# A change to a kernel

A Trainium2 kernel in raw Bass. Each change is traced through the code before it is run; then its result is given, and at the end why.

## The inputs

From the reference program:

~~~python
D_MODEL = 1024
BATCH = 1
SEQ = 256
DEPTH = 1
HEAD_DIM = 64
MIX_WIDTH = D_MODEL
A_WIDTH = D_MODEL // 4
A_HEADS = A_WIDTH // HEAD_DIM
A_DK = HEAD_DIM
A_DV = HEAD_DIM
B_WIDTH = D_MODEL // 2
B_BLOCKS = B_WIDTH // HEAD_DIM
B_CONV = 4
LRU_C = 8.0
C_WIDTH = MIX_WIDTH - A_WIDTH - B_WIDTH
C_HEADS = C_WIDTH // HEAD_DIM
C_DV = HEAD_DIM
C_DK = C_DV // 2
C_GATE_RANK = 16
C_GATE_NORM = 16.0
CHUNK = 64
D_FF = 2688
FFN_CONV = 3
EPS = 1e-6
F_FLOOR = 1e-20
IN_SIZES = (A_HEADS * A_DK, A_HEADS * A_DK, A_HEADS * A_DV, A_HEADS * A_DV,
            B_WIDTH, B_WIDTH,
            C_HEADS * C_DK, C_HEADS * C_DK, C_WIDTH, C_WIDTH, C_GATE_RANK)
IN_SPLITS = tuple(int(s) for s in np.cumsum(IN_SIZES)[:-1])
IN_COLS = int(sum(IN_SIZES))
DEPTH_2 = 2
BLK = 128
GRID_W = 64
WIN_HEADS = 4
WIN_KV_HEADS = 2
WINDOW = 128
MLA_HEADS = 4
MLA_Q_RANK = 256
MLA_KV_RANK = 128
MLA_NOPE = 64
MLA_ROPE = 32
MLA_V = 64
AX_HEADS = 4
AX_KV_HEADS = 2
DIFF_HEADS = 4
DIFF_QK = 32
def setup_inputs(seed=0):
    out = dict(first_inputs(seed))
    for name, value in second_inputs(seed + 1).items():
        if name != "x":
            out[name + "_2"] = value
    return out
def setup_inputs(seed=0):
    import zlib
    import numpy as np
    out = dict(_drawn_inputs(seed))
    spreads = {}
    factors = {'hgrn_norm': 3.765,
     'rg_b_a': 8.0,
     'rg_b_x': 4.866,
     'gla_b_gate': 4.128,
     'gla_norm': 3.719,
     'win_sink_2': 8.0,
     'mla_q_norm_2': 8.0,
     'mla_kv_norm_2': 8.0,
     'ax_q_norm_2': 8.0,
     'ax_k_norm_2': 8.0,
     'diff_subln_2': 8.0}
    for name, (base, spread) in spreads.items():
        noise = np.random.default_rng([zlib.crc32(name.encode()), seed]).standard_normal(out[name].shape)
        drawn = base * np.exp(spread * noise) if base else spread * noise
        out[name] = jnp.asarray(drawn.astype(out[name].dtype))
    for name, factor in factors.items():
        out[name] = (out[name] * factor).astype(out[name].dtype)
    return out
~~~

## The kernel

This version passes the check below. Parts that the changes do not touch are left out, as marked.

~~~python
from contextlib import ExitStack
import numpy as np
import concourse.bass as bass
from concourse import mybir
from concourse.alu_op_type import AluOpType as ALU
F32 = mybir.dt.float32
BF16 = mybir.dt.bfloat16
I32 = mybir.dt.int32
F32R = mybir.dt.float32r
ACT = mybir.ActivationFunctionType
X = mybir.AxisListType.X
P = 128
S = 256
M = S // P
D = 1024
KD = D // P
HALF = 512
HD = 64
A_Q, A_F, A_I, A_G, B_X, B_G, C_Q, C_K, C_V, C_G, C_LR = 0, 256, 512, 768, 1024, 1536, 2048, 2176, 2304, 2560, 2816
IN1 = 2832
LR_RANK = 16
# ... lines 22 to 44 left out
WCOLS = 256
# ... lines 46 to 51 left out
FFN_TILES = [FT1] + [FT2] * (2 * LAYERS)
BY_TOKENS = 2
# ... lines 54 to 60 stand in the diff
for _l in range(LAYERS):
    CHUNKS += [("ffn", 1 + 2 * _l, j) for j in range(FT2)]
    CHUNKS += [("in2", _l, j) for j in range(len(IN2_CHUNKS))] + [("out2", _l, j) for j in range(4)]
    CHUNKS += [("ffn", 2 + 2 * _l, j) for j in range(FT2)]
CHUNK_NO = {c: i for i, c in enumerate(CHUNKS)}
# ... lines 66 to 109 left out
class Signal:
    def __init__(self, sem):
        self.sem, self.n, self.at, self.counted = sem, 0, {}, False
    def one(self, event=None, by=1):
        self.n += by
        self.at[event] = self.n
        return by
    def dma(self, event=None):
        return self.one(event, 16)
# ... lines 119 to 123 left out
def program(nc, A, C, out):
    ctx = ExitStack()
    with ctx:
        def sb(name, shape, dt=F32):
            return ctx.enter_context(nc.sbuf_tensor(name, shape, dt))
        bank = [ctx.enter_context(nc.psum_tensor(f"bank{i}", [P, HALF], F32)) for i in range(8)]
        signals = []
        def signal(name):
            signals.append(Signal(ctx.enter_context(nc.semaphore(name))))
            return signals[-1]
# ... lines 134 to 137 left out
        bias_loaded = signal("biases_loaded")
        norm_rows_loaded, gains_loaded = signal("norm_rows_loaded"), signal("layer_gains_loaded")
# ... lines 140 to 145 stand in the diff
        gate_done, up_done, down_done, sum_done = (signal(n) for n in ("gate_done", "up_done", "down_done", "ffn_sum_done"))
        gate_side, gate_summed, up_side = signal("gate_side_copied"), signal("gate_summed"), signal("up_side_copied")
# ... lines 148 to 157 left out
        t_copied_v, t_copied_a = signal("features_copied_vector"), signal("features_copied_scalar")
        tok_copied_a = signal("tokens_copied_scalar")
# ... lines 160 to 183 left out
        hi_gu = [sb(f"hi_gu{i}", [P, KD * WCOLS], F32R) for i in range(2)]
        lo_gu = [sb(f"lo_gu{i}", [P, KD * WCOLS], F32R) for i in range(2)]
        st_dn = [sb(f"st_dn{i}", [P, D]) for i in range(2)]
# ... lines 187 to 189 left out
        xTh, xTl = xT[:, :, 0, :], xT[:, :, 1, :]
# ... lines 191 to 198 left out
        hi_dn = [over(f"hi_dn{i}", D, (at_down, at_proj)[i // 2] + 4 * D * (i % 2)) for i in range(RING)]
        lo_dn = [over(f"lo_dn{i}", D, (at_down, at_proj)[i // 2] + 4 * (KD * WCOLS + D * (i % 2))) for i in range(RING)]
# ... lines 201 to 261 left out
        lr, wup = c(S), c(P)
# ... lines 263 to 267 left out
        wab = [t_[:, :, :].rearrange("p a b -> p (a b)").rearrange("p (b j) -> p b j", b=4) for t_ in (nonlin, act32)]
# ... lines 269 to 297 left out
        SCALE_A, SCALE_B, SCALE_C, SCALE_D = HD ** -0.5, (NOPE + ROPE) ** -0.5, HD ** -0.5, 32 ** -0.5
        gv, at = {}, 0
# ... lines 300 to 305 stand in the diff
        mq = n[:, :, 0:384].rearrange("p m (h d) -> p m h d", d=96)
        mkk = n[:, :, 384:768].rearrange("p m (h d) -> p m h d", d=96)
# ... lines 308 to 330 left out
        def high_of(c):
            return (hi_out2 if third_place(c) else hi_out3) if outside_ring(c) else hi_gu[c % 2]
        def low_of(c):
# ... lines 334 to 341 stand in the diff
        def cols_view(t_, c):
            return t_[:, :].rearrange("p (k n) -> p k n", k=KD)[:, :, 0:width_of(c)]
        def pair_view(t_, c):
            return t_[:, :].rearrange("p (w k n) -> p w k n", w=2, k=KD)
        def split_view(t_, c):
            return t_[:, :] if width_of(c) == WCOLS else cols_view(t_, c)
        def split_views(tensors, c):
            kind, _, j = CHUNKS[c]
            heads = {2: 2, 6: 4, 7: 4}.get(j) if kind == "in2" else None
            if heads is None:
                return [tuple(split_view(t_, c) for t_ in tensors)]
            staged = tensors[0][:, :].rearrange("p (k a b d) -> p b k a d", k=KD, a=heads, b=2)
            kept = [t_[:, :].rearrange("p (k b a d) -> p b k a d", k=KD, a=heads, b=2) for t_ in tensors[1:]]
            return [(staged[:, b], *(t_[:, b] for t_ in kept)) for b in range(2)]
        def cols_source(c, c0, width):
            kind, st, j = CHUNKS[c]
            w = {"t": A["w_in"][0], "tok": A["w_in"][0], "out": A["w_out"][0], "in2": A["w_in_2"][st], "out2": A["w_out_2"][st]}[kind]
            return w[:, c0:c0 + width].rearrange("(k p) n -> p k n", p=P)
        def pieces_of(c):
# ... lines 361 to 363 left out
            return [({"t": (T_ORDER * 2)[j], "tok": TOK_ORDER[j % 4], "out": j * WCOLS, "out2": j * WCOLS}[kind], width_of(c))]
        def pair_source(c, w):
            _, f, j = CHUNKS[c]
            if f == 0:
                m = (A["ffn_w_gate"], A["ffn_w_val"])[w][0][:, j * P:(j + 1) * P]
            else:
                m = A["ffn_w_gu_2"][(f - 1) // 2, (f - 1) % 2][:, w * DFF2 + j * P:w * DFF2 + (j + 1) * P]
            return m.rearrange("(k p) n -> p k n", p=P)
        def down_source(g):
            f = max(i for i in range(len(FFN_FIRST)) if FFN_FIRST[i] <= g)
            m = A["ffn_w_down"][0] if f == 0 else A["ffn_w_down_2"][(f - 1) // 2, (f - 1) % 2]
# ... lines 375 to 380 left out
        def wait_low(eng, c):
            s = wt_low_p if c in low_by_pool else wt_low_v
            eng.wait_ge(s.sem, s[c])
# ... lines 384 to 394 left out
        def wait_used(eng, c):
            kind, st, j = CHUNKS[c]
            if kind == "ffn":
                eng.wait_ge(up_done.sem, up_done[tile_no(st, j)])
            elif kind == "t" or kind == "in2" and j in FEATURES2:
                eng.wait_ge(t_done.sem, t_done[c, 1 if width_of(c) == WCOLS else 0])
            else:
                eng.wait_ge(tok_done.sem, tok_done[c, 1])
# ... lines 403 to 417 left out
        def wait_summed(eng, i, m, h):
# ... lines 419 to 421 left out
            else:
                eng.wait_ge(tok_done.sem, tok_done[CHUNK_NO[kind, st, 2 * h + 1], m])
        def sync_program(sp):
            def load_cols(c):
                if c >= 2:
                    wait_low(sp, c - 2)
                at, ld = 0, wt_loaded[c % 2]
                for c0, width in pieces_of(c):
                    sp.dma_start(cols_view(st_gu[c % 2], c)[:, :, at:at + width], cols_source(c, c0, width)).then_inc(
                        ld.sem, ld.dma(c if at + width == width_of(c) else None))
                    at += width
            def load_pair(c):
                wait_low(sp, c - 2)
                ld = wt_loaded[c % 2]
                sp.dma_start(pair_view(st_gu[c % 2], c)[:, 0], pair_source(c, 0)).then_inc(ld.sem, ld.dma())
                sp.dma_start(pair_view(st_gu[c % 2], c)[:, 1], pair_source(c, 1)).then_inc(ld.sem, ld.dma(c))
            def load_down(g):
                if g >= 2:
                    sp.wait_ge(dn_low.sem, dn_low[g - 2])
                ld = dn_loaded[g % 2]
                sp.dma_start(st_dn[g % 2][:, :], down_source(g)).then_inc(ld.sem, ld.dma(g))
            def ffn_first_loads(f):
                for j in range(2):
                    load_pair(CHUNK_NO["ffn", f, j])
                if f in (2, 4):
                    sp.wait_ge(up_proj.sem, up_proj[(f - 2) // 2, 1, 1])
                for j in range(2):
                    load_down(tile_no(f, j))
            def norm_rows(i):
                sp.wait_ge(normed_v.sem, normed_v[i - 1, 1, 1])
                if i == 2:
                    sp.dma_start(gb[:, 0, :], all_partitions(A["norm_final"], D)).then_inc(norm_rows_loaded.sem, norm_rows_loaded.dma(i))
                else:
                    for w, name in enumerate(("ln_g_2", "ln_b_2")):
                        sp.dma_start(gb[:, w, :], all_partitions(A[name][(i - 3) // 3, (i - 3) % 3], D)).then_inc(
                            norm_rows_loaded.sem, norm_rows_loaded.dma(i))
            def ffn_loads(f):
                for j0 in range(2, FFN_TILES[f], 2):
# ... lines 460 to 462 left out
                    if f == 0 and j0 == 8:
                        sp.dma_start(staged_distances, C["distances"]).then_inc(bias_loaded.sem, bias_loaded.dma())
                    if f == 0 and j0 == 12:
                        sp.dma_start(staged_slopes, C["slopes"]).then_inc(bias_loaded.sem, bias_loaded.dma())
                    if f == 0 and j0 == 16:
                        sp.dma_start(rope, C["rope"].rearrange("p m a b -> p m (a b)")).then_inc(bias_loaded.sem, bias_loaded.dma("all"))
                        layer_vectors(0)
                    for j in here:
                        load_pair(CHUNK_NO["ffn", f, j])
                    for j in here:
                        load_down(tile_no(f, j))
            def layer_vectors(l):
                for at, name, block in ((0, "mla_q_norm_2", 0), (1, "mla_q_norm_2", 1), (2, "mla_kv_norm_2", 0)):
                    sp.dma_start(lat_gain[:, at:at + 1], A[name][l, block * P:(block + 1) * P].rearrange("(p a) -> p a", a=1)).then_inc(
                        gains_loaded.sem, gains_loaded.dma())
                for name in ("ax_q_norm_2", "ax_k_norm_2", "diff_subln_2", "win_sink_2"):
                    sp.dma_start(gv[name], all_partitions(A[name][l], gv[name].shape[1])).then_inc(gains_loaded.sem, gains_loaded.dma())
                sp.dma_start(gv["lam"], all_partitions(A["diff_lambda_2"][l].rearrange("a b -> (a b)"), 128)).then_inc(gains_loaded.sem, gains_loaded.dma())
                sp.dma_start(gv["init"], all_partitions(C["lam_init"][l], 2)).then_inc(gains_loaded.sem, gains_loaded.dma(l))
            for m in range(M):
                sp.dma_start(x[:, m, :], A["x"][0, m * P:(m + 1) * P, :]).then_inc(x_loaded[m].sem, x_loaded[m].dma(0))
            sp.dma_start(ident[:, :], C["ident"]).then_inc(ident_loaded.sem, ident_loaded.dma(0))
            load_cols(0)
            for name, count in PARS[1:]:
                v = A[name]
                v = v if len(v.shape) == 1 else (v.rearrange("a n -> (a n)") if len(v.shape) == 2 else v.rearrange("a b n -> (a b n)"))
                sp.dma_start(rows[PAR_AT[name]:PAR_AT[name] + count, :], v.rearrange("(a n) -> a n", n=P)).then_inc(rows_loaded.sem, rows_loaded.dma())
            sp.dma_start(rows2[0:3 * FT1, :], A["ffn_conv_w"].rearrange("a b n -> (a b n)").rearrange("(a n) -> a n", n=P)).then_inc(
                rows_loaded.sem, rows_loaded.dma())
# ... lines 492 to 506 stand in the diff
            ffn_first_loads(0)
            sp.wait_ge(h_low.sem, h_low[1, 1, 1])
            ffn_loads(0)
            for l in range(LAYERS):
                ffn_first_loads(1 + 2 * l)
                ffn_loads(1 + 2 * l)
                for j in range(len(IN2_CHUNKS)):
                    load_cols(CHUNK_NO["in2", l, j])
                    if j == 3:
                        sp.wait_ge(dn_low.sem, dn_low[tile_no(1 + 2 * l, FT2 - 1)])
                        sp.dma_start(wuq3, A["mla_w_uq_2"][l].rearrange("(k p) n -> p k n", p=P)).then_inc(up_weights_loaded.sem, up_weights_loaded.dma())
                        sp.dma_start(wukv2, A["mla_w_ukv_2"][l]).then_inc(up_weights_loaded.sem, up_weights_loaded.dma(l))
                for j in range(2):
                    load_cols(CHUNK_NO["out2", l, j])
                norm_rows(4 + 3 * l)
                for j in range(2, 4):
                    load_cols(CHUNK_NO["out2", l, j])
                ffn_first_loads(2 + 2 * l)
                if l + 1 < LAYERS:
                    sp.wait_ge(h_low.sem, h_low[("mix", l), 1, 1])
                    layer_vectors(l + 1)
                ffn_loads(2 + 2 * l)
            for m in range(M):
                for h in range(2):
                    sp.wait_ge(normed_v.sem, normed_v[LAST, m, h])
                    sp.dma_start(out[0, m * P:(m + 1) * P, h * HALF:(h + 1) * HALF], x[:, m, h * HALF:(h + 1) * HALF]).then_inc(
                        stored.sem, stored.dma((m, h)))
            sp.wait_ge(stored.sem, stored[1, 1])
        def pool_program(pool):
            def weights_low(c):
                pool.wait_ge(wt_high.sem, wt_high[c])
                for staged, high, low in split_views([st_gu[c % 2], high_of(c), low_of(c)], c):
                    i = pool.tensor_tensor(low, staged, high.bitcast(F32), ALU.subtract)
                i.then_inc(wt_low_p.sem, wt_low_p.one(c))
# ... lines 541 to 545 left out
            weights_low(0)
            def k_factors(lev):
# ... lines 548 to 554 stand in the diff
                    pool.wait_ge(scored.sem, scored[lev - 2, 1])
                pool.tensor_tensor(ks[:, z], gk, e3, ALU.mult).then_inc(k_decayed.sem, k_decayed.one(lev))
# ... lines 557 to 567 left out
            def rotate(m, a, b_, cosv, sinv, heads, event=None):
# ... lines 569 to 577 left out
                pool.tensor_tensor(a, a, t2, ALU.subtract).then_inc(own_p.sem, own_p.one())
# ... lines 579 to 613 left out
        def tensor_program(pe):
            def mm3(o, lhs, rhs, start, stop, **kw):
                pe.matmul(o, lhs[0], rhs[0], start=start, stop=False, **kw)
                pe.matmul(o, lhs[0], rhs[1], start=False, stop=False, **kw)
                return pe.matmul(o, lhs[1], rhs[0], start=False, stop=stop, **kw)
# ... lines 619 to 642 left out
            def t_block(c, z, b, first=False):
# ... lines 644 to 661 left out
                i.then_inc(t_done.sem, t_done.one((c, z)))
            def token_half(c, m, o, event=None):
# ... lines 664 to 670 left out
                i.then_inc(tok_done.sem, tok_done.one((c, m)))
# ... lines 672 to 675 left out
                g, c = tile_no(f, j), CHUNK_NO["ffn", f, j]
# ... lines 677 to 695 left out
            def gate_up_tokens(f, j, m, event=None, turned=None):
                g, c = tile_no(f, j), CHUNK_NO["ffn", f, j]
# ... lines 698 to 701 left out
                for k in range(KD):
# ... lines 703 to 706 left out
                    i = mm3(o, (xTh[:, k, ts], xTl[:, k, ts]), (hv[:, :, k, :], lv[:, :, k, :]), k == 0, k == KD - 1)
                done = tok_gate_up if m == 0 else up_done
                i.then_inc(done.sem, done.one(g))
            def down(f, j, m):
# ... lines 711 to 715 left out
                for h in range(2):
                    hs, ts = slice(h * HALF, (h + 1) * HALF), slice(m * P, (m + 1) * P)
                    i = mm3(bank[2 * m + h][:, :], (actTh[:, t, ts], actTl[:, t, ts]), (hi_dn[t][:, hs], lo_dn[t][:, hs]),
# ... lines 719 to 723 left out
            def ffn(f, i, src):
# ... lines 725 to 765 left out
            pe.wait_ge(t_copied_v.sem, t_copied_v["q0"])
            t_block(2, 0, 4)
# ... lines 768 to 785 stand in the diff
                            if z == 1:
                                pe.wait_ge(z_in.sem, z_in[0])
                        else:
                            pe.wait_ge(t_copied_a.sem, t_copied_a[c - 1, z])
                        t_block(c, z, 6 + z)
                else:
                    if j == 4:
                        pe.wait_ge(t_copied_a.sem, t_copied_a[c - 1, 1])
                    elif j in (5, 6):
                        pe.wait_ge(lru_gate_ok.sem, lru_gate_ok[6 - j, 1])
                    else:
                        pe.wait_ge(tok_copied_a.sem, tok_copied_a[c - 1, 1])
# ... lines 798 to 819 left out
                i.then_inc(o_done.sem, o_done.one((m, part)))
# ... lines 821 to 827 stand in the diff
            chunk(0)
            pe.wait_ge(t_copied_v.sem, t_copied_v["q2"])
            pe.wait_ge(t_copied_a.sem, t_copied_a["k2"])
            pe.wait_ge(forget_in.sem, forget_in[0])
            for lev in range(LEV_N):
# ... lines 833 to 837 left out
                if lev < LEV_N - 1:
# ... lines 839 to 845 stand in the diff
                    fill(7, 3)
# ... lines 847 to 856 left out
            def out_part(m, j, blocks):
                cn = CHUNK_NO["out", 0, j]
                hv, lv = cols_view(high_of(cn), cn), cols_view(low_of(cn), cn)
                ts = slice(m * P, (m + 1) * P)
                wait_low(pe, cn)
                for k in blocks:
                    i = mm3(bank[2 * m + j // 2][:, (j % 2) * WCOLS:(j % 2 + 1) * WCOLS], (xTh[:, k, ts], xTl[:, k, ts]), (hv[:, k, :], lv[:, k, :]),
                            k == 2 and j % 2 == 0, k == KD - 1, skip_group_check=True)
                if blocks[-1] == KD - 1:
                    i.then_inc(tok_done.sem, tok_done.one((cn, m)))
# ... lines 867 to 884 left out
            ffn(0, 1, n)
# ... lines 886 to 897 left out
            def mixers(l):
                i = 3 + 3 * l
                def half(c, z):
# ... lines 901 to 912 left out
                    p.then_inc(t_done.sem, t_done.one((cn, z)))
# ... lines 914 to 1040 left out
                def out_part(m, j, q):
# ... lines 1042 to 1049 left out
                    if q == 1:
                        p.then_inc(tok_done.sem, tok_done.one((cn, m)))
# ... lines 1052 to 1106 left out
        def scalar_program(act):
            def weights_high(c):
                act.wait_ge(wt_loaded[c % 2].sem, wt_loaded[c % 2][c])
                used = before_in_ring(c)
                if used is not None and used >= 0:
                    wait_used(act, used)
                for staged, high in split_views([st_gu[c % 2], high_of(c)], c):
                    i = act.activation(high, staged, ACT.Copy)
                i.then_inc(wt_high.sem, wt_high.one(c))
            def down_weights_high(g):
# ... lines 1117 to 1119 left out
                act.activation(hi_dn[g % RING][:, :], st_dn[g % 2][:, :], ACT.Copy).then_inc(dn_high.sem, dn_high.one(g))
            def turned_high(event, m, quads=(0, 1)):
                for q in quads:
                    act.wait_ge(h_turned.sem, h_turned[event, m, q])
                    act.activation(hT_quad(xTh, m, q), turn_bank(event, m, q)[:, :].rearrange("p (a b) -> p a b", a=4), ACT.Copy).then_inc(
                        h_high.sem, h_high.one((event, m, q)))
            def first_norm():
                for m in range(M):
# ... lines 1128 to 1131 left out
                    for q in ((0, 1) if m == 0 else (1,)):
                        qs_ = slice(q * HALF, (q + 1) * HALF)
                        act.activation(n[:, m, qs_], x[:, m, qs_], ACT.Copy, scale=rs[:, m:m + 1]).then_inc(normed_a.sem, normed_a.one((0, m, q)))
                    if m == 0:
                        act.wait_ge(first_cols_turned.sem, first_cols_turned[0])
                        act.activation(par1[:, 0:8], bank[0][:, 0:8], ACT.Copy).then_inc(first_cols_ok.sem, first_cols_ok.one(0))
# ... lines 1138 to 1174 left out
            def first_downs(f):
                if f % 2 == 0:
                    last = CHUNK_NO["out" if f == 0 else "out2", 0 if f == 0 else (f - 2) // 2, 3]
                    act.wait_ge(tok_done.sem, tok_done[last, 1])
                for j in range(2):
                    down_weights_high(tile_no(f, j))
            def ffn(f):
# ... lines 1182 to 1190 left out
                for j in range(by_tokens):
                    g = tile_no(f, j)
                    act.wait_ge(act_turned.sem, act_turned[g])
                    act.activation(actTh[:, g % RING, :], bank[4 + g % 2][:, S:2 * S], ACT.Copy).then_inc(prod_high.sem, prod_high.one(g))
                    weights_high(CHUNK_NO["ffn", f, j] + 2)
                    for jd in downs_after(f, j):
                        down_weights_high(tile_no(f, jd))
                for j in range(by_tokens, tiles):
# ... lines 1199 to 1201 left out
                    act.activation(nonlin[:, t, :], gate[:, S:2 * S], ACT.Copy).then_inc(gate_side.sem, gate_side.one(g))
# ... lines 1203 to 1211 left out
                    act.activation(act32[:, t, :], up[:, S:2 * S], ACT.Copy).then_inc(up_side.sem, up_side.one(g))
                    follows = CHUNK_NO["ffn", f, j] + 2 < len(CHUNKS)
                    if follows and j < tiles - 1:
                        weights_high(CHUNK_NO["ffn", f, j] + 2)
                    act.wait_ge(prod_done.sem, prod_done[g])
                    act.activation(actTh[:, g % RING, :], act32[:, t, :], ACT.Copy).then_inc(prod_high.sem, prod_high.one(g))
                    if follows and j == tiles - 1:
                        weights_high(CHUNK_NO["ffn", f, j] + 2)
# ... lines 1220 to 1222 left out
            act.dma_start(rows[0:8, :], A["norm_mix"].rearrange("a n -> (a n)").rearrange("(a n) -> a n", n=P)).then_inc(
                mix_gain_loaded.sem, mix_gain_loaded.dma(0))
            act.preload_act_table(ACT.Sqrt)
            first_norm()
            weights_high(1)
# ... lines 1228 to 1234 left out
            act.activation(spl, spl, ACT.Copy, scale=-8.0).then_inc(softplus_ok.sem, softplus_ok.one(0))
            act.wait_ge(t_done.sem, t_done[0, 1])
            act.activation(gq[:, 1, :], bank[5][:, 0:S], ACT.Copy).then_inc(t_copied_a.sem, t_copied_a.one("q1"))
# ... lines 1238 to 1254 stand in the diff
            act.wait_ge(own_a.sem, own_a.n)
            act.activation(a2, a2, ACT.Exp, scale=-1.0).then_inc(own_a.sem, own_a.one())
# ... lines 1257 to 1260 left out
            def decays(lev):
# ... lines 1262 to 1264 left out
                if lev > 1:
                    act.wait_ge(q_decayed.sem, q_decayed[lev - 1])
# ... lines 1267 to 1273 stand in the diff
                    act.activation(xp(b)[:, 3:3 + S] if j < 2 else gbt[:, b, :], bank[6 + z][:, 0:S], ACT.Copy).then_inc(
                        t_copied_a.sem, t_copied_a.one((c, z)))
                else:
                    act.wait_ge(tok_done.sem, tok_done[c, z])
# ... lines 1278 to 1284 stand in the diff
                dst, bias = ((ra, "rg_b_a"), (gi, "rg_b_x"))[g]
                for pair in range(2):
                    act.wait_ge(lru_gated.sem, lru_gated[g, pair])
                    for b in (2 * pair, 2 * pair + 1):
                        i = act.activation(dst[:, b, :], bank[6 + pair][:, (b % 2) * S:(b % 2 + 1) * S], ACT.Sigmoid, bias=col(bias, b))
                    i.then_inc(lru_gate_ok.sem, lru_gate_ok.one((g, pair)))
# ... lines 1291 to 1296 left out
            for z in range(2):
                half_chunk(0, z)
# ... lines 1299 to 1305 stand in the diff
                    decays(lev + 2)
                if lev == 6:
# ... lines 1308 to 1324 left out
                if lev == 5:
# ... lines 1326 to 1328 left out
                    i.then_inc(own_a.sem, own_a.one())
                    act.wait_ge(own_a.sem, own_a.n)
# ... lines 1331 to 1337 stand in the diff
            for b in range(4):
                w, sl = (len(BANK_HEADS[b]), BANK_SLOT[b]) if b < 2 else (1, BANK_SLOT[b])
                act.wait_ge(scored.sem, scored[LEV_N - 1, 0])
                act.activation(scoreT[:, 2, sl:sl + w, :], bank[b if b < 2 else 2 + b][:, 0:w * P].rearrange("p (a b) -> p a b", a=w), ACT.Copy).then_inc(
                    last_copied.sem, last_copied.one(b))
            weights_high(CHUNK_NO["out", 0, 1])
            act.wait_ge(lru_out.sem, lru_out[0])
            act.wait_ge(tok_done.sem, tok_done[11, 1])
            act.activation(xTh[:, 2:6, :], gi, ACT.Copy).then_inc(lru_high.sem, lru_high.one(0))
            act.preload_act_table(ACT.Sqrt)
            head_squares(0, 0, ee)
            head_squares(1, 2, dd)
# ... lines 1350 to 1352 left out
            weights_high(CHUNK_NO["out", 0, 2])
            for j, dst in enumerate((0, 1, 6, 7)):
                act.wait_ge(heads_turned.sem, heads_turned[j])
                act.activation(xTh[:, dst, :], bank[4 + j][:, 0:S], ACT.Copy, scale=head_gain(j)).then_inc(heads_high.sem, heads_high.one(j))
            weights_high(CHUNK_NO["out", 0, 3])
# ... lines 1358 to 1360 left out
            ffn(0)
            norm(2)
            def mixers(l):
                def project(c, z):
                    cn, b = CHUNK_NO["in2", l, c], (bank[(0, 2)[c] + z] if c < 2 else bank[6 + z])
                    done = t_done if c in FEATURES2 else tok_done
                    act.wait_ge(done.sem, done[cn, z])
                    if c not in FEATURES2:
                        dst, src = copied_views(b, l, c, z)
                        p = act.activation(dst, src, ACT.Copy)
                    elif c == 5 or c == 3:
                        at = z if c == 5 else 2
                        act.activation(cT[:, at, :], b[:, 0:S], ACT.Copy, scale=lat_gain[:, at:at + 1])
                        p = act.activation(sqT[:, at, :], b[:, 0:S], ACT.Square)
                    else:
                        dst, scale = {2: (winq, SCALE_A), 6: (difq, SCALE_D), 7: (difk, 1.0)}[c]
                        p = act.activation(dst[:, z, :], b[:, 0:S], ACT.Copy, scale=scale)
# ... lines 1378 to 1391 left out
                def probabilities(u):
# ... lines 1393 to 1395 left out
                    act.activation(ptb[:, u % 2, :], bank[3][:, :], ACT.Copy).then_inc(prob_copied.sem, prob_copied.one((l, u)))
                project(0, 1)
                project(1, 1)
                weights_high(CHUNK_NO["in2", l, 3])
                act.wait_ge(axial_var.sem, axial_var[l])
                act.activation(hr[:, :, 2:8], hr[:, :, 2:8], ACT.Sqrt).then_inc(axial_dev.sem, axial_dev.one(l))
                weights_high(CHUNK_NO["in2", l, 4])
# ... lines 1403 to 1406 left out
                weights_high(CHUNK_NO["in2", l, 5])
# ... lines 1408 to 1412 left out
                for s in range(units):
# ... lines 1414 to 1421 left out
                    if s in (3, 5):
# ... lines 1423 to 1425 left out
                        act.activation(n[:, m, 0:384], bank[5][:, 0:384], ACT.Copy, scale=lat[:, m, 0:1]).then_inc(
# ... lines 1427 to 1449 left out
        def vector_program(dve):
            def weights_low(c):
                if c in low_by_pool:
                    return
                dve.wait_ge(wt_high.sem, wt_high[c])
                for staged, high, low in split_views([st_gu[c % 2], high_of(c), low_of(c)], c):
                    i = dve.tensor_tensor(low, staged, high.bitcast(F32), ALU.subtract)
                i.then_inc(wt_low_v.sem, wt_low_v.one(c))
            def down_weights_low(g):
                dve.wait_ge(dn_high.sem, dn_high[g])
                dve.tensor_tensor(lo_dn[g % RING][:, :], st_dn[g % 2][:, :], hi_dn[g % RING][:, :].bitcast(F32), ALU.subtract).then_inc(
# ... lines 1461 to 1463 left out
            def turned_low(event, m, quads=(0, 1)):
                for q in quads:
                    dve.wait_ge(h_high.sem, h_high[event, m, q])
                    dve.tensor_tensor(hT_quad(xTl, m, q), turn_bank(event, m, q)[:, :].rearrange("p (a b) -> p a b", a=4),
                                      hT_quad(xTh, m, q).bitcast(F32), ALU.subtract).then_inc(h_low.sem, h_low.one((event, m, q)))
# ... lines 1469 to 1569 left out
            def ffn(f):
# ... lines 1571 to 1578 left out
                for j in range(by_tokens):
                    g = tile_no(f, j)
                    dve.wait_ge(prod_high.sem, prod_high[g])
                    dve.tensor_tensor(actTl[:, g % RING, :], bank[4 + g % 2][:, S:2 * S], actTh[:, g % RING, :].bitcast(F32), ALU.subtract).then_inc(
                        prod_low.sem, prod_low.one(g))
                    weights_low(CHUNK_NO["ffn", f, j] + 2)
                    for jd in downs_after(f, j):
                        down_weights_low(tile_no(f, jd))
                for j in range(by_tokens, tiles):
# ... lines 1588 to 1607 left out
                    follows = CHUNK_NO["ffn", f, j] + 2 < len(CHUNKS)
                    if follows and j < tiles - 1:
                        weights_low(CHUNK_NO["ffn", f, j] + 2)
                    dve.wait_ge(prod_high.sem, prod_high[g])
                    dve.tensor_tensor(actTl[:, g % RING, :], act32[:, t, :], actTh[:, g % RING, :].bitcast(F32), ALU.subtract).then_inc(
                        prod_low.sem, prod_low.one(g))
                    if follows and j == tiles - 1:
                        weights_low(CHUNK_NO["ffn", f, j] + 2)
# ... lines 1616 to 1618 left out
            weights_low(1)
# ... lines 1620 to 1624 left out
            dve.tensor_tensor(lbt, bounds, bounds, ALU.subtract).then_inc(lb_diff.sem, lb_diff.one(0))
# ... lines 1626 to 1630 left out
            dve.tensor_tensor(lb, lbt, lbt, ALU.subtract).then_inc(own_v.sem, own_v.one())
            own()
            dve.tensor_scalar(oml, lb, -1.0, 1.0, ALU.mult, ALU.add).then_inc(lb_ok.sem, lb_ok.one(0))
            dve.wait_ge(t_done.sem, t_done[0, 0])
            dve.tensor_copy(gq[:, 0, :], bank[1][:, 0:S]).then_inc(t_copied_v.sem, t_copied_v.one("q0"))
# ... lines 1636 to 1642 stand in the diff
            dve.wait_ge(key_sig.sem, key_sig[0])
            dve.wait_ge(lb_ok.sem, lb_ok[0])
            for b in range(2):
                dve.tensor_scalar(gk[:, b, :], gk[:, b, :], oml[:, b:b + 1], None, ALU.mult)
                dve.tensor_scalar(lf[:, b, :], ee[:, b * S:(b + 1) * S], oml[:, b:b + 1], lb[:, b:b + 1], ALU.mult, ALU.add).then_inc(
# ... lines 1648 to 1659 stand in the diff
            own()
            dve.wait_ge(forget_log.sem, forget_log[0])
# ... lines 1662 to 1666 left out
            def decays(lev):
# ... lines 1668 to 1674 left out
                dve.tensor_tensor(dd.rearrange("p (n w) -> p n w", w=2 * s_), cw, mid, ALU.subtract).then_inc(dist_in.sem, dist_in.one(lev))
# ... lines 1676 to 1714 left out
            for lev in range(LEV_N - 1):
# ... lines 1716 to 1730 left out
                if lev == 6:
# ... lines 1732 to 1735 left out
                        k = dve.scalar_tensor_tensor(out=rm, in0=rm, scalar=1.0, in1=xpv[:, m, :, 0:S], op0=ALU.add, op1=ALU.mult)
                    k.then_inc(own_v.sem, own_v.one())
# ... lines 1738 to 1744 stand in the diff
            for b in range(4):
                dve.tensor_tensor_scan(gi[:, b, :], aa[:, b, :], ra[:, b, :], 0.0, ALU.mult, ALU.add).then_inc(lru_state.sem, lru_state.one(b))
# ... lines 1747 to 1749 left out
            weights_low(CHUNK_NO["out", 0, 0])
            dve.wait_ge(lru_high.sem, lru_high[0])
            dve.tensor_tensor(xTl[:, 2:6, :], gi, xTh[:, 2:6, :].bitcast(F32), ALU.subtract).then_inc(mix_low.sem, mix_low.one("lru"))
            head_sums(0, ee)
            gated(0)
            weights_low(CHUNK_NO["out", 0, 1])
# ... lines 1756 to 1765 left out
            weights_low(CHUNK_NO["out", 0, 2])
            for j, dst in enumerate((0, 1, 6, 7)):
                dve.wait_ge(heads_high.sem, heads_high[j])
                dve.scalar_tensor_tensor(out=xTl[:, dst, :], in0=bank[4 + j][:, 0:S], scalar=head_gain(j), in1=xTh[:, dst, :].bitcast(F32),
                                         op0=ALU.mult, op1=ALU.subtract).then_inc(mix_low.sem, mix_low.one(j))
            weights_low(CHUNK_NO["out", 0, 3])
            norm_behind_out(1, 0)
            first_downs(0)
            ffn(0)
            norm(2)
            def mixers(l):
                def project(c, z):
                    cn, b = CHUNK_NO["in2", l, c], (bank[(0, 2)[c] + z] if c < 2 else bank[6 + z])
                    done = t_done if c in FEATURES2 else tok_done
# ... lines 1780 to 1794 left out
                def lambda_and_sink():
# ... lines 1796 to 1803 left out
                    dve.tensor_tensor(lam, lexp[:, 0:1], lexp[:, 1:2], ALU.subtract).then_inc(own_v.sem, own_v.one())
# ... lines 1805 to 1980 left out
~~~

## The check

Each version is built for the chip and then run in the instruction-level simulator with its race detector on. The run must end, and the outputs must be finite and agree with the reference within bounds. A version can fail by a data race, a semaphore race, a deadlock, NaN or inf, wrong values, a read of memory that it has not written, or a refusal by the build. The simulator fills memory that was never written with NaN and refuses most reads of bytes that still belong to an earlier tile.

## Change 1, to the kernel above

~~~diff
--- before.py
+++ after.py
@@ -54,7 +54,7 @@
 FFN_FIRST = [sum(FFN_TILES[:f]) for f in range(len(FFN_TILES))]
 TAIL = 4
 RING = 4
-T_ORDER = [A_Q, A_F, C_Q, C_LR, B_X, B_X + 256, B_G, B_G + 256]
+T_ORDER = [A_Q, A_F, C_Q, B_X, B_X + 256, B_G, B_G + 256]
 TOK_ORDER = [A_I, A_G, C_V, C_G]
 CHUNKS = ([("t", 0, j) for j in range(len(T_ORDER))] + [("tok", 0, j) for j in range(len(TOK_ORDER))]
           + [("out", 0, j) for j in range(4)] + [("ffn", 0, j) for j in range(FT1)])
@@ -140,6 +140,7 @@
         up_weights_loaded, stored = signal("mla_weights_loaded"), signal("output_stored")
         wt_loaded = [signal(f"weights_loaded{i}") for i in range(2)]
         dn_loaded = [signal(f"down_loaded{i}") for i in range(2)]
+        lr_loaded, lr_high, lr_low, lr_done = (signal(n) for n in ("rank_loaded", "rank_high", "rank_low", "rank_product_done"))
         wt_high, wt_low_v, wt_low_p = signal("weights_high"), signal("weights_low_vector"), signal("weights_low_pool")
         dn_high, dn_low = signal("down_high"), signal("down_low")
         t_done, tok_done = signal("feature_product_done"), signal("token_product_done")
@@ -300,6 +301,7 @@
         for name, width in GAINS:
             gv[name] = gains[:, at:at + width]
             at += width
+        lr_st, lr_hi, lr_lo = (t_[:, 0:KD * LR_RANK] for t_ in (st_dn[0], hi_dn[0], lo_dn[0]))
         wuq3 = st_dn[0][:, 0:768].rearrange("p (k n) -> p k n", k=2)
         wukv2 = st_dn[1][:, 0:HALF]
         lsum, lexp, lam, nsink = small[:, 0, 0:2], small[:, 1, 0:2], small[:, 2, 0:1], small[:, 3, 0:4]
@@ -334,8 +336,6 @@
             return (lo_out2 if third_place(c) else lo_out3) if outside_ring(c) else lo_gu[c % 2]
         def width_of(c):
             kind, st, j = CHUNKS[c]
-            if kind == "t" and T_ORDER[j] == C_LR:
-                return LR_RANK
             if kind == "in2":
                 return sum(width for _, width in IN2_CHUNKS[j])
             return WCOLS
@@ -492,15 +492,18 @@
             sp.dma_start(rows2[3 * FT1:4 * FT1, :], A["ffn_conv_b"].rearrange("a n -> (a n)").rearrange("(a n) -> a n", n=P)).then_inc(
                 rows_loaded.sem, rows_loaded.dma("all"))
             load_cols(1)
+            sp.dma_start(lr_st.rearrange("p (k n) -> p k n", k=KD), A["w_in"][0].rearrange("(k p) n -> p k n", p=P)[:, :, C_LR:C_LR + LR_RANK]).then_inc(
+                lr_loaded.sem, lr_loaded.dma(0))
             sp.wait_ge(cleared_p.sem, cleared_p["gates"])
             for g, name in enumerate(("rg_w_a", "rg_w_x")):
                 for two in range(2):
                     sp.dma_start(wab[g][two * 64:two * 64 + 64, :, two * 64:two * 64 + 64],
                                  A[name][0].rearrange("(b t) i j -> t i b j", t=2)[two]).then_inc(gates_loaded.sem, gates_loaded.dma())
             sp.dma_start(wup[0:LR_RANK, :], A["gla_w_gate_up"][0]).then_inc(gates_loaded.sem, gates_loaded.dma("all"))
+            load_cols(2)
             sp.dma_start(masks, C["masks"].bitcast(F32)).then_inc(mask_loaded.sem, mask_loaded.dma())
             sp.dma_start(keep, C["keep"]).then_inc(mask_loaded.sem, mask_loaded.dma("all"))
-            for c in range(2, CHUNK_NO["ffn", 0, 0]):
+            for c in range(3, CHUNK_NO["ffn", 0, 0]):
                 load_cols(c)
             sp.wait_ge(lru_state.sem, lru_state[3])
             sp.dma_start(gb[:, 0, :], all_partitions(A["norm_ffn"][0], D)).then_inc(norm_rows_loaded.sem, norm_rows_loaded.dma(1))
@@ -548,7 +551,7 @@
                 z = lev % 2
                 pool.wait_ge(decay_ok.sem, decay_ok[lev])
                 if lev < LEV_N - 1:
-                    pool.wait_ge(wt_low_v.sem, wt_low_v[lev + 4])
+                    pool.wait_ge(wt_low_v.sem, wt_low_v[lev + 3])
                 else:
                     pool.wait_ge(lru_rem.sem, lru_rem[0])
                 if lev > 2:
@@ -768,18 +771,17 @@
             pe.wait_ge(t_copied_a.sem, t_copied_a["q1"])
             t_block(2, 1, 5)
             pe.wait_ge(t_copied_v.sem, t_copied_v["f0"])
-            wait_low(pe, 3)
+            pe.wait_ge(lr_low.sem, lr_low[0])
             for k in range(KD):
-                i = mm3(bank[6][0:P, 0:S], (hi_gu[1][:, :].rearrange("p (k n) -> p k n", k=KD)[:, k, 0:P],
-                                            lo_gu[1][:, :].rearrange("p (k n) -> p k n", k=KD)[:, k, 0:P]),
-                        (xTh[:, k, :], xTl[:, k, :]), k == 0, k == KD - 1)
-            i.then_inc(t_done.sem, t_done.one((3, 0)))
+                ks_ = slice(k * LR_RANK, (k + 1) * LR_RANK)
+                i = mm3(bank[6][0:LR_RANK, 0:S], (lr_hi[:, ks_], lr_lo[:, ks_]), (xTh[:, k, :], xTl[:, k, :]), k == 0, k == KD - 1)
+            i.then_inc(lr_done.sem, lr_done.one(0))
             pe.wait_ge(t_copied_a.sem, t_copied_a["lr"])
             pe.wait_ge(gates_loaded.sem, gates_loaded["all"])
             pe.wait_ge(t_copied_a.sem, t_copied_a["f1"])
             pe.matmul(bank[7][:, 0:S], wup[0:LR_RANK, :], lr[0:LR_RANK, :], start=True, stop=True).then_inc(z_done.sem, z_done.one(0))
             def chunk(j):
-                c = 4 + j
+                c = 3 + j
                 if j < 4:
                     for z in range(2):
                         if j == 0:
@@ -821,7 +823,7 @@
             def lru_gates(g):
                 for pair in range(2):
                     pe.wait_ge(lru_conv.sem, lru_conv[3])
-                    pe.wait_ge(tok_copied_a.sem, tok_copied_a[9 - g, pair])
+                    pe.wait_ge(tok_copied_a.sem, tok_copied_a[8 - g, pair])
                     for b in (2 * pair, 2 * pair + 1):
                         i = pe.matmul(bank[6 + pair][:, (b % 2) * S:(b % 2 + 1) * S], wab[g][:, b, :], xc[:, b, :], start=True, stop=True)
                     i.then_inc(lru_gated.sem, lru_gated.one((g, pair)))
@@ -839,7 +841,7 @@
                     scores(lev, 0, 0, 0)
                     scores(lev, 1, 1, 1)
                 else:
-                    pe.wait_ge(tok_copied_a.sem, tok_copied_a[11, 1])
+                    pe.wait_ge(tok_copied_a.sem, tok_copied_a[10, 1])
                     fill(7, 4)
                     pe.wait_ge(selected.sem, selected[lev - 1, 1, 0])
                     scores(lev, 0, 0, 1, (False,))
@@ -1238,17 +1240,18 @@
             weights_high(2)
             act.wait_ge(t_done.sem, t_done[1, 1])
             act.activation(zf[:, 1, :], bank[7][:, 0:S], ACT.Copy).then_inc(t_copied_a.sem, t_copied_a.one("f1"))
-            weights_high(3)
+            act.wait_ge(lr_loaded.sem, lr_loaded[0])
+            act.activation(lr_hi, lr_st, ACT.Copy).then_inc(lr_high.sem, lr_high.one(0))
             act.wait_ge(t_copied_v.sem, t_copied_v["f0"])
             act.wait_ge(t_copied_a.sem, t_copied_a["f1"])
             act.activation(ee[:, 0:512], zf.rearrange("p a b -> p (a b)"), ACT.Sigmoid).then_inc(forget_sig.sem, forget_sig.one(0))
             act.activation(gk[:, 0:2, :], zf, ACT.Sigmoid, scale=-1.0).then_inc(key_sig.sem, key_sig.one(0))
+            weights_high(3)
             act.wait_ge(t_done.sem, t_done[2, 1])
             act.activation(gk[:, 2, :], bank[5][:, 0:S], ACT.Copy).then_inc(t_copied_a.sem, t_copied_a.one("k2"))
+            act.wait_ge(lr_done.sem, lr_done[0])
+            act.activation(lr[0:LR_RANK, :], bank[6][0:LR_RANK, 0:S], ACT.Copy).then_inc(t_copied_a.sem, t_copied_a.one("lr"))
             weights_high(4)
-            act.wait_ge(t_done.sem, t_done[3, 0])
-            act.activation(lr[0:LR_RANK, :], bank[6][0:LR_RANK, 0:S], ACT.Copy).then_inc(t_copied_a.sem, t_copied_a.one("lr"))
-            weights_high(5)
             act.wait_ge(z_in.sem, z_in[0])
             act.wait_ge(forget_in.sem, forget_in[0])
             act.activation(a2, z2, ACT.Abs).then_inc(own_a.sem, own_a.one())
@@ -1267,7 +1270,7 @@
                     act.wait_ge(k_decayed.sem, k_decayed[lev - 1])
                 act.activation(ee, dd, ACT.Exp, scale=-1.0).then_inc(decay_ok.sem, decay_ok.one(lev))
             def half_chunk(j, z):
-                c = 4 + j
+                c = 3 + j
                 if j < 4:
                     b = 2 * (j % 2) + z
                     act.wait_ge(t_done.sem, t_done[c, z])
@@ -1278,7 +1281,7 @@
                     act.activation(ig[:, z, (j - 4) * 256:(j - 3) * 256], bank[6 + z][:, 0:WCOLS], ACT.Copy).then_inc(
                         tok_copied_a.sem, tok_copied_a.one((c, z)))
             def last_tap(b):
-                act.wait_ge(t_copied_a.sem, t_copied_a[4 + b // 2, 1])
+                act.wait_ge(t_copied_a.sem, t_copied_a[3 + b // 2, 1])
                 act.activation(xc[:, b, :], xp(b)[:, 3:3 + S], ACT.Identity, scale=col("rg_conv_w", 12 + b), bias=col("rg_conv_b", b)).then_inc(
                     lru_tap.sem, lru_tap.one(b))
             def lru_gates(g):
@@ -1299,7 +1302,7 @@
             decays(1)
             for lev in range(LEV_N):
                 if lev < LEV_N - 2:
-                    weights_high(lev + 6)
+                    weights_high(lev + 5)
                 if lev + 1 < 8:
                     half_chunk(lev + 1, 0)
                 if lev + 2 < LEV_N:
@@ -1331,7 +1334,7 @@
                     act.activation(ra, aa, ACT.Square).then_inc(lru_square.sem, lru_square.one(0))
                 if lev == 6:
                     act.activation(gbt, gbt, ACT.Gelu_apprx_tanh).then_inc(lru_gelu.sem, lru_gelu.one(0))
-            act.wait_ge(tok_copied_a.sem, tok_copied_a[11, 1])
+            act.wait_ge(tok_copied_a.sem, tok_copied_a[10, 1])
             for m in range(M):
                 act.activation(sil[:, m, :].rearrange("p (a b) -> p a b", a=2),
                                ig[:, m, :].rearrange("p (a b) -> p a b", a=4)[:, 1:4:2, :], ACT.Silu).then_inc(gate_silu.sem, gate_silu.one(m))
@@ -1636,7 +1639,8 @@
             weights_low(2)
             dve.wait_ge(t_done.sem, t_done[1, 0])
             dve.tensor_copy(zf[:, 0, :], bank[6][:, 0:S]).then_inc(t_copied_v.sem, t_copied_v.one("f0"))
-            weights_low(3)
+            dve.wait_ge(lr_high.sem, lr_high[0])
+            dve.tensor_tensor(lr_lo, lr_st, lr_hi.bitcast(F32), ALU.subtract).then_inc(lr_low.sem, lr_low.one(0))
             dve.wait_ge(t_done.sem, t_done[2, 0])
             dve.tensor_scalar(gq[:, 2, :], bank[4][:, 0:S], 32 ** -0.5, None, ALU.mult).then_inc(t_copied_v.sem, t_copied_v.one("q2"))
             dve.wait_ge(forget_sig.sem, forget_sig[0])
@@ -1648,12 +1652,12 @@
                     own_v.sem, own_v.one())
             own()
             dve.tensor_scalar(lf[:, 0:2, :], lf[:, 0:2, :], F_FLOOR, None, ALU.max).then_inc(forget_in.sem, forget_in.one(0))
-            weights_low(4)
+            weights_low(3)
             dve.wait_ge(z_done.sem, z_done[0])
             dve.tensor_scalar(z2, bank[7][:, 0:S], col("gla_b_gate"), None, ALU.add).then_inc(z_in.sem, z_in.one(0))
             dve.wait_ge(z_in.sem, z_in[0])
             dve.tensor_scalar(z3, z2, 0.0, 1.0 / 16, ALU.min, ALU.mult).then_inc(own_v.sem, own_v.one())
-            weights_low(5)
+            weights_low(4)
             dve.wait_ge(z_log.sem, z_log[0])
             own()
             dve.scalar_tensor_tensor(out=lf[:, 2, :], in0=a2, scalar=-1.0 / 16, in1=z3, op0=ALU.mult, op1=ALU.add).then_inc(own_v.sem, own_v.one())
@@ -1738,7 +1742,7 @@
                     own()
                     dve.tensor_scalar(ra, ra, -1.0, 2.0 ** -116, ALU.mult, ALU.max).then_inc(lru_rem.sem, lru_rem.one(0))
                 if lev < 6:
-                    weights_low(lev + 6)
+                    weights_low(lev + 5)
                 if lev + 2 < LEV_N:
                     factors(lev + 2, gq, qs, q_decayed)
             dve.wait_ge(lru_u.sem, lru_u[0])
~~~

### Trace

1. The hunks, in order.
 - T_ORDER drops C_LR: 8 entries become 7, so every later chunk number falls by one.
 - Four semaphores are added: lr_loaded, lr_high, lr_low, lr_done.
 - lr_st, lr_hi and lr_lo are the first KD*16 = 128 columns of st_dn[0], hi_dn[0] and lo_dn[0].
 - width_of loses its LR_RANK case.
 - SP: a DMA into lr_st, load_cols(2) moved ahead of the masks, and the loop starts at 3.
 - Pool: wt_low_v index lev+4 becomes lev+3.
 - PE: the rank product reads lr_hi/lr_lo into bank[6][0:16]; chunk uses c = 3+j; tok_copied_a 9-g becomes 8-g and 11 becomes 10.
 - ACT: lr_hi copy, reordered weights_high, lr copy behind lr_done, half_chunk c = 3+j, last_tap 3+b//2, weights_high(lev+5), tok_copied_a[10,1].
 - DVE: lr_lo, weights_low 3 and 4, then lev+5.

2. The numbering. Old: t 0..7, tok 8..11, out 12..15. New: t 0..6 (A_Q 0, A_F 1, C_Q 2, B_X 3 and 4, B_G 5 and 6), tok 7..10, out 11..14, ffn from 15. `(T_ORDER * 2)[j]` keeps the right column for j = 0..6. `TOK_ORDER[j % 4]` uses the local j, so tok is right too.

3. Loop indices. PE `chunk(j)` with c = 3+j gives 3 for j = 0, 6 for j = 3, and 7..10 for j = 4..7. half_chunk matches. lru_gates waits on tok_copied_a[8-g], that is 8 and 7, the old 9 and 8 less one. For the ACT and DVE splits, weights 3 and 4 come before the loop and lev+5 from lev = 0 gives 5, so none is skipped. The DVE bound lev < 6 ends at 10, the last tok chunk. These agree.

4. Who writes lr_st, lr_hi and lr_lo before their reads? SP writes 128 columns, seen as [P, 8, 16], from `[:, :, C_LR:C_LR + LR_RANK]`; 2816+16 = 2832 = IN1, in bounds. ACT waits lr_loaded, copies to lr_hi (F32R storage), and increments lr_high. DVE waits lr_high, writes lr_lo, and increments lr_low. PE waits lr_low and reads columns k*16..k*16+15. For k = 0 that is 0..15, for k = 4 it is 64..79, for k = 7 it is 112..127. Each read has its writer and a wait.

5. Could load_down(0) overwrite st_dn[0] too early? It has no dn_low wait because g < 2. SP has already passed `sp.wait_ge(lru_state.sem, lru_state[3])`, which DVE increments long after lr_lo on its own queue, and the lr_lo write waited on lr_high. The staging reads are therefore behind it. Whether the space under hi_dn[0]/lo_dn[0] is shared with something live early lies in the left-out `over` lines.

6. Bank 6 for the rank product. Its last reader was the DVE copy zf[:,0], and PE waits t_copied_v["f0"] first. ACT reads bank[6][0:16] behind lr_done, and PE waits t_copied_a["lr"] before the gate product. The operands keep 16 partitions on lr and wup. The order closes here.

7. Does the reordered start lock up? ACT weights_high(3) waits wt_loaded[1][3]; SP load_cols(3) waits wait_low(1), which DVE reaches early. The ring predecessor is presumably chunk 1, whose t_done[1,1] was already waited for. ACT then waits t_done[2,1], which on PE needs only low(2) and the q copies, and then lr_done, which needs lr_low. DVE gives lr_low before it waits for forget_sig. No cycle here.

8. Hard-coded chunk numbers that the diff leaves alone. The scalar program after the last-level score copies still has:
 `act.wait_ge(lru_out.sem, lru_out[0])`
 `act.wait_ge(tok_done.sem, tok_done[11, 1])`
 `act.activation(xTh[:, 2:6, :], gi, ACT.Copy).then_inc(lru_high.sem, lru_high.one(0))`
 Before the change, 11 was the last tok chunk (C_G), and the wait named the last projections that read xTh before it is overwritten. Chunk 11 is now ("out", 0, 0). Does the key (11, 1) still exist? Yes: out_part ends with `i.then_inc(tok_done.sem, tok_done.one((cn, m)))`, with cn = CHUNK_NO["out", 0, 0] = 11 and m = 1. The lookup therefore names a later value of the same semaphore, at out chunk 0's last block for m = 1.

9. Can PE reach that value first? Increments on tok_done come from tok chunks 7..10 with two halves each, eight in all, then from output parts. The awaited count is at least nine, and (11, 1) comes only when `blocks[-1] == KD - 1`. Its blocks read xTh[:, k], k = 2..7 and 0, 1. Blocks 2..5 are written by the very activation behind the wait. DVE's low part of them waits `lru_high.sem, lru_high[0]`, which that activation raises, and only then gives mix_low["lru"]. Blocks 0, 1, 6, 7 are written by the later ACT loop `heads_high.one(j)`, also behind the wait on the same queue.

10. Is there another way round? PE's waits before out_part are in left-out lines, but a correct product needs mix_low of "lru" and of the heads, and all of these start from ACT activations placed after the wait. The squares (head_squares) feeding DVE's head normalisation are also behind it. Nothing else increments tok_done to the (11, 1) count: layer token chunks come after all of this on PE. The cycle is ACT waits for PE's out part 0, PE waits for mix_low, DVE waits for lru_high, and ACT has not issued it.

11. Other places that could fail earlier: low_by_pool, before_in_ring, outside_ring and third_place are left out, so parity-dependent choices for out chunks cannot be judged. The printed early lines are consistent.

12. Weighing. The moved rank staging closes through lr_loaded, lr_high, lr_low and lr_done. The stale literal `tok_done[11, 1]` in the scalar program now names an event that depends on ACT's own later work, on every schedule. The forecast is a stall of ACT, PE and DVE around the first output projection.

Verdict before the run: it deadlocks (chance of passing: 4 in 100).

### Result

The version deadlocked.

~~~text
DeadlockException: Deadlock detected!
simulate(): machine quiescent with 11 timeline(s) still parked — deadlock:
  Core 0: DVE waits for ACT, ACT waits for PE, PE waits for DVE.
  Core 0: DVE is stuck at I-11662 (TensorTensor, kernel.py:1756): lru_high (Sem205) is 0 and must be >= 1. ACT I-9122 (Activation, kernel.py:1349) would add 1, but ACT is stuck at it.
  Core 0: ACT is stuck at I-9122 (Activation, kernel.py:1349): token_product_done (Sem129) is 8 and must be >= 13. PE I-988 (Matmult, kernel.py:621) would add 1, but comes 69 instructions after I-914, where PE is stuck; 39 more instructions would add to it.
  Core 0: PE is stuck at I-914 (EventSemaphore, just before kernel.py:619): mix_low (Sem190) is 0 and must be >= 1. DVE I-11662 (TensorTensor, kernel.py:1756) would add 1, but DVE is stuck at it; 4 more instructions would add to it.
  Core 0: PL is stuck at I-14177 (TensorCopy, kernel.py:605): biases_loaded (Sem110) is 0 and must be >= 48. SP I-14453 (DMACopy, kernel.py:464) would add
~~~

## Trying a fix

Steps 8 to 10 found it. ACT at kernel.py:1349 waits for token_product_done 13, `tok_done[11, 1]`, which stands at 8. PE lacks mix_low, and DVE at 1756 lacks ACT's lru_high. The message is cut at SP. `T_ORDER` moved C_G to 10; the wait must follow.

~~~diff
--- before.py
+++ after.py
@@ -1346,5 +1346,5 @@
             weights_high(CHUNK_NO["out", 0, 1])
             act.wait_ge(lru_out.sem, lru_out[0])
-            act.wait_ge(tok_done.sem, tok_done[11, 1])
+            act.wait_ge(tok_done.sem, tok_done[10, 1])
             act.activation(xTh[:, 2:6, :], gi, ACT.Copy).then_inc(lru_high.sem, lru_high.one(0))
             act.preload_act_table(ACT.Sqrt)
~~~

The wait falls to 8, the count already reached, so ACT can raise lru_high, DVE can raise mix_low and PE can start the output parts. It still orders the writes of xTh behind the last projection that reads them. The risk is a second fault behind this one: output and ffn chunks changed parity, and the ring's left-out helpers may hold literal numbers. No other stale number is visible in the printed lines, so a pass is likelier than not. Chance of passing: 77 in 100.

The patched version passed the check.

The run confirms that the deadlock is gone and that no second fault shows in the simulator; the patched version was not run on a chip. The patch cures the fault and adds no order: the wait names the last token chunk again, as before the change. It gives up no part of the change. The parity shift of the output and ffn chunks, which the forecast feared, raised no fault, though no run tested it alone.

## Why change 1 failed

A wait must not need an increment that depends on the waiter's own later instruction. The rule comes from the code and the message. The stale key still resolves because `out_part` increments `tok_done.one((cn, m))` for the new chunk 11. Before the change 11 named the last token chunk, whose products precede the output parts and read `xTh` before it is overwritten. The semaphore cycle has no exit, so a chip would hang too (not run).

The trace in hindsight. The verdict was right. Steps 8 to 10 decided it, and they hold: the stale literal, the key that still resolves, and the cycle. Step 9's eight increments and its "at least nine" agree with the message. Step 7 guessed the ring predecessor of chunk 3, and steps 5 and 11 left the `over` lines and the ring helpers open. The pass of the patched version shows that these raised no fault in the simulator, and settles nothing about the chip. The trace never tested Pool's `lev + 3` index beyond listing it.

To carry over. When an entry is removed from a list whose positions serve as event keys, check every literal key on every engine, and recount what a stale key names now: it may still resolve, to an event behind the waiter itself.
